# One layer step: short convolution, HGRN2 recurrence and top-4 mixture of experts

A Trainium2 kernel in raw Bass, and a series of changes to it. Each change is traced through the code, then its result is given.

The kernel runs a mixer on 320 token rows and then adds the output of 32 routed experts to the rows held in `xb`. A round serves 64 slots per expert: PE gathers the chosen rows, multiplies them with gate, up and down matrices that SP streams through `ring`, and scatters the result back, while ACT and DVE copy, split and combine the values in `ps`. Expert loops have two unrolled experts and six trips of five, and buffers such as `eh` and `PT` rotate over five places. Each engine has its own instruction stream, and the order between them comes from counting semaphores. Many of these start with a credit of `START`, which is 1, so on them a wait of the form `n + 1 + START` means that item n is finished.

## The inputs

The reference program's inputs, by name, type and shape:

~~~text
x_prompt: float32 [1, 256, 1024]
x_sample: float32 [8, 8, 1024]
state_conv: float32 [1, 8, 2, 512]
state_hgrn: float32 [1, 8, 4, 128, 128]
lb_logits: float32 [2, 512]
norm_mix_w: float32 [1, 1024]
w_in: float32 [1, 1024, 3584]
conv_w: float32 [1, 3, 512]
conv_b: float32 [1, 512]
gnorm_w: float32 [1, 512]
w_out: float32 [1, 1024, 1024]
norm_ffn_w: float32 [1, 1024]
router_w: float32 [1, 1024, 32]
router_b: float32 [1, 32]
w_gate: float32 [1, 32, 1024, 1024]
b_gate: float32 [1, 32, 1024]
w_up: float32 [1, 32, 1024, 1024]
b_up: float32 [1, 32, 1024]
w_down: float32 [1, 32, 1024, 1024]
b_down: float32 [1, 32, 1024]
final_norm_w: float32 [1024]
~~~

## The kernel

This version passes the check below. Parts that the changes do not touch are left out, as marked.

~~~python
import concourse.bass as bass
from concourse import mybir
from contextlib import ExitStack
def hybrid_shortconv_hgrn2_moe_step(nc, A):
    f32, bf16, u8 = mybir.dt.float32, mybir.dt.bfloat16, mybir.dt.uint8
    i32, u32 = mybir.dt.int32, mybir.dt.uint32
    ALU, ACT, AX = mybir.AluOpType, mybir.ActivationFunctionType, mybir.AxisListType
    D = 1024
    KT = D // 128
    NP, NSEQ, LS = 256, 8, 8
    NT = NP + NSEQ * LS
    TOK = [(0, 128), (128, 128), (256, 64)]
    NH = 4
    E = 32
    SLOTS = 64
    ROUNDS = NT // SLOTS
    HALF = D // 2
    WIDE = [D, D, HALF]
    TOPK = 4
    LIMIT, ALPHA, EPS = 7.0, 1.702, 1e-6
    NLEV = 7
    NR = 16
    W_CHUNK = {"f": (2, 8), "q": (4, 6), "i": (6, 10), "g": (8, 12), "cg": (10, 2), "vc": (12, 4), "bg": (14, 0)}
    L_S0, L_BIAS, L_WOUT = 0, 18, 20
    LPE = 12
    MATS = 3 * E
    GROUP_AT = (8, 12, 0, 4, 16)
    NG_ = len(GROUP_AT)
    SLOTS_IN_RING = 4 * NG_
    FIRST = 2
    PER_LOOP = NG_
    LOOPS = (E - FIRST) // PER_LOOP
    ML = 3 * PER_LOOP
    I_GATE, I_UP, I_DOWN = [0] + [3 * j - 1 for j in range(1, E)], [1] + [3 * j for j in range(1, E)], [3 * j + 4 for j in range(E - 1)] + [MATS - 1]
    BEFORE_LOOP = I_GATE[FIRST]
    HALVES_TO, HALVES_FROM = 12, MATS - 12
    def matrix_of(i):
        for m, at in enumerate((I_GATE, I_UP, I_DOWN)):
            if i in at:
                return at.index(i), m
    def used_after(at, j):
        return 4 * (at[j] + 1)
    def buf(j):
        return j % PER_LOOP
    def loads_of(g):
        return len(range(g, MATS, NG_))
    def ring_value(L):
        special = (L_S0, L_S0 + 1, L_S0 + NR, L_S0 + NR + 1, L_BIAS, L_BIAS + 1)
        return 16 * sum(1 for q in range(L % NR, L + 1, NR) if q not in special)
    UNITS = ([("f", h) for h in range(NH)] + [("q", h) for h in range(NH)]
             + [("i", b) for b in range(3)] + [("g", h) for h in range(NH)]
             + [("cg", c) for c in range(NH)] + [("vc", c) for c in range(NH)] + [("bg", c) for c in range(NH)])
    UIDX = {u: n for n, u in enumerate(UNITS)}
    UNITS_OF = [(len(UNITS) + 1) // 2, len(UNITS) // 2]
    STEPS = ([("lev", l, p) for l in range(NLEV + 1) for p in range(2)] + [("pause",), ("cross",)] + [("o", h) for h in range(NH)]
             + [("ss", h) for h in range(NH)] + [("ktok",), ("stp",)] + [("sts", p) for p in range(2)])
    STEPS[10:10] = [("s0q", p) for p in range(2)]
    SCHED = []
# ... lines 59 to 65 left out
    LGB = [5, 0, 1]
    LAST = [0, 6, 3]
    def load_done(L):
        for kind, (l0, _) in W_CHUNK.items():
            if l0 <= L < l0 + 2:
                return 1 + (UIDX[(kind, 2)] if kind == "i" else UIDX[(kind, 2 * (L - l0) + 1)])
    ctx = ExitStack()
    with ctx:
        def sb(name, shape, dt=f32):
            return ctx.enter_context(nc.sbuf_tensor(name, shape, dt))
        def sem(name):
            return ctx.enter_context(nc.semaphore(name))
# ... lines 78 to 80 left out
        RT = sb("RT", [128, 2560])
# ... lines 82 to 129 left out
        PT = [R4[:, at:at + NT // 2].bitcast(bf16) for at in (1920, 2080, 2240, 1536, 1696)]
# ... lines 131 to 166 left out
        P = sb("P", [128, 4, 2 * SLOTS], bf16)
        eh = sb("eh", [128, PER_LOOP, SLOTS], bf16)
        PTLast = sb("PTLast", [128, NT])
        ps = ctx.enter_context(nc.psum_tensor("ps", [128, 8, 512], f32))
# ... lines 171 to 175 left out
        constIn, maskInSem, parIn, routerIn, histIn = sem("const_in"), sem("mask_in"), sem("par_in"), sem("router_in"), sem("hist_in")
        s0In, biasIn = sem("s0_in"), sem("bias_in")
        s0Out, stOut, tailOut, yOut = sem("s0_out"), sem("state_out"), sem("tail_out"), sem("y_out")
        parMM, histMM, xTMM, projMM, levMM, oMM = sem("par_mm"), sem("hist_mm"), sem("xT_mm"), sem("proj_mm"), sem("lev_mm"), sem("o_mm")
        s0qMM, s0qOut = sem("s0q_mm"), sem("s0q_out")
        ssMM, kTokMM, stPMM, stSMM, tailMM = sem("ss_mm"), sem("ktok_mm"), sem("stp_mm"), sem("sts_mm"), sem("tail_mm")
        woutMM, x2TMM, lgMM, posMM = sem("wout_mm"), sem("x2T_mm"), sem("lg_mm"), sem("pos_mm")
        wUsed = sem("w_used")
        xgMM, gtMM, xgTMM, hidTMM, scatMM = sem("xg_mm"), sem("gt_mm"), sem("xgT_mm"), sem("hidT_mm"), sem("scat_mm")
        unitOut = [sem(f"unit_out{n}") for n in range(2)]
        ssqDone, rootDone, expDone = sem("ssq_done"), sem("root_done"), sem("lbexp_done")
        gSig, crossOut, oSq, oRoot = sem("gsig"), sem("cross_out"), sem("osq"), sem("oroot")
        kTokOut, tailTOut = sem("ktok_out"), sem("tailT_out")
# ... lines 189 to 198 left out
                                                         sem("mask_out"))
        prep, gatesDone, aDone, uDone, tDone = sem("prep"), sem("gates_done"), sem("a_done"), sem("u_done"), sem("t_done")
        hidDone, xgTOut, accDone = sem("hid_done"), sem("xgT_out"), sem("acc_done")
        posShift, finDone, normed = sem("pos_shift"), sem("fin_done"), sem("normed")
        finScale, fnwIn, ptLastOut = sem("fin_scale"), sem("fnw_in"), sem("pt_last_out")
        yHigh, yRest, yMid, yLow = sem("y_high"), sem("y_rest"), sem("y_mid"), sem("y_low")
        aloneP, aloneV, aloneT, aloneA, aloneS = sem("alone_pool"), sem("alone_dve"), sem("alone_pe"), sem("alone_act"), sem("alone_sp")
        warm = sem("warm")
        busyOut = sem("busy_out")
        identIn, foldOut, foldMM, finFoldMM, earlyP = sem("ident_in"), sem("fold_out"), sem("fold_mm"), sem("fin_fold_mm"), sem("early_p")
        rwOut = sem("rw_out")
        lgPartMM, lgPartOut = sem("lg_part_mm"), sem("lg_part_out")
        vSelDone, s0Scaled, tailIn, biasDone, biasPart, biasRest, ehDone = (sem("vsel_done"), sem("s0_scaled"), sem("tail_in"),
# ... lines 212 to 219 left out
        def slot_k(L, cols):
            return ring[:, L % NR, :].rearrange("p (k n) -> p k n", n=cols)
# ... lines 222 to 225 left out
        START = 1
        def bank(h):
            return 2 + 2 * (h % 2) + h // 2
        def credit(eng, *sems):
            for s in sems:
                eng.sem_inc(s, START)
        def count_of_rounds(eng):
            return eng.value_load(roundsT[0:1, :], min_val=1, max_val=ROUNDS)
        def further_rounds(eng, one_round, close_round=lambda r: None, rounds=None, ending=lambda: None):
            rounds = count_of_rounds(eng) if rounds is None else rounds
            with eng.If(rounds < 2):
                ending()
                eng.nop()
            with eng.Else():
                close_round(0)
                with eng.Fori(1, ROUNDS) as r:
                    with eng.If(rounds > r):
                        one_round(r)
                        close_round(r)
                        eng.nop()
                    with eng.Else():
                        eng.nop()
                ending()
                eng.nop()
        block = ctx.enter_context(nc.Block())
        @block.sync
        def _(sp):
            def load_matrix(i, e, m):
                g = i % NG_
                at = GROUP_AT[g]
                sp.dma_start(ring[:, at:at + 4, :].rearrange("p s n -> p (s n)"), w_exp[m][e]).then_inc(groupIn[g], 16)
                sp.sem_inc(lateIn[g], 16)
            def load_half(i, e, m, half):
# ... lines 259 to 262 left out
            def load_quarter(i, e, m, n, arrived):
                sp.dma_start(ring[:, GROUP_AT[i % NG_] + n, :], w_exp[m][e, :, 2 * D * n:2 * D * n + 2 * D]).then_inc(arrived, 16)
            def load_in(L, col):
                sp.dma_start(slot_k(L, 256), w_in[:, :, 256 * col:256 * col + 256]).then_inc(ringIn[L % NR], 16)
# ... lines 267 to 284 left out
            for m in range(3):
                for part in range(4):
                    sp.dma_start(biasRaw[32 * part:32 * part + 32, D * m:D * m + D], b_exp[m]).then_inc(biasIn, 16)
            for c in range(4):
                sp.wait_ge(projMM, load_done(L_WOUT + c - NR))
# ... lines 290 to 302 left out
            load_matrix(2, *matrix_of(2))
            sp.wait_ge(woutMM, 3)
            load_matrix(3, *matrix_of(3))
            load_half(4, *matrix_of(4), 1)
            for i in range(NG_, MATS):
                e, m = matrix_of(i)
                used = lambda n: 4 * (i - NG_) + n + START
                if i < HALVES_TO or i >= HALVES_FROM:
                    sp.wait_ge(wUsed, used(2))
                    load_half(i, e, m, 0)
                    if i == MATS - 1:
                        sp.wait_ge(wUsed, used(3))
                        load_quarter(i, e, m, 2, lateIn[i % NG_])
                        sp.wait_ge(wUsed, used(4))
                        load_quarter(i, e, m, 3, endIn)
                    else:
                        sp.wait_ge(wUsed, used(4))
                        load_half(i, e, m, 1)
                else:
                    sp.wait_ge(wUsed, used(4))
                    load_matrix(i, e, m)
            sp.wait_ge(roundsDone, 1)
            NEXT = MATS - NG_ + 2
            def all_loads(r):
                for i in range(BEFORE_LOOP):
                    sp.wait_ge(wUsed, r * (LPE * E) + 4 * max(0, i - NG_ + 1) + START)
                    load_matrix(i, *matrix_of(i))
                with sp.Fori(0, LOOPS) as it:
                    for i in range(BEFORE_LOOP, BEFORE_LOOP + ML):
                        sp.wait_ge(wUsed, r * (LPE * E) + it * (4 * ML) + (4 * (i - NG_ + 1) + START))
                        j, m = matrix_of(i)
                        load_matrix(i, it * PER_LOOP + j, m)
                sp.wait_ge(wUsed, r * (LPE * E) + 4 * (MATS - NG_) + START)
                load_matrix(MATS - 1, E - 1, 2)
                sp.sem_inc(endIn, 16)
                sp.wait_ge(wUsed, r * (LPE * E) + 4 * NEXT + START)
                sp.sem_inc(aloneS, 1)
            yp = A["y_prompt"][0].rearrange("(b p) d -> b p d", p=128)
            ys = A["y_sample"].rearrange("s t d -> (s t) d")
            def outputs():
                sp.wait_ge(wUsed, 4 * NEXT + START)
                sp.dma_start(fnw[0], A["final_norm_w"].partition_broadcast(128)).then_inc(fnwIn, 16)
                for half in range(2):
                    w = A["final_norm_w"][HALF * half:HALF * half + HALF]
                    sp.dma_start(fnw[2][64 * half:64 * half + 64], w.partition_broadcast(64)).then_inc(fnwIn, 16)
                for b in range(2):
                    sp.wait_ge(finDone, b + 1)
                    sp.dma_start(yp[b], yout[:, b, :]).then_inc(yOut, 16)
                sp.wait_ge(finDone, 3)
                for half in range(2):
                    sp.dma_start(ys[:, HALF * half:HALF * half + HALF], yout[64 * half:64 * half + 64, 2, 0:HALF]).then_inc(yOut, 16)
# ... lines 354 to 359 left out
        def _(pool):
# ... lines 361 to 367 left out
            for p in range(2):
                pool.tensor_tensor(vSel[p], v[:, 2, 128 * p:128 * p + 128].unsqueeze(1).broadcast_to([128, 4, 128]),
                                   seqMask[:, 0:4].unsqueeze(2).broadcast_to([128, 4, 128]), ALU.mult).then_inc(vSelDone, 1)
            for n in range(2):
                pool.wait_ge(unitOut[n], UNITS_OF[n])
# ... lines 373 to 375 left out
            def pick(value, par):
                pool.sem_inc(aloneP, 1)
                pool.tensor_copy(eh[:, par, :], expCol[:, value].broadcast_to([128, SLOTS])).then_inc(ehDone, 1)
            pool.wait_ge(tailIn, 1)
            def one_round(r):
                pool.wait_ge(ehDone, r * (E + 1) + START)
                pool.wait_ge(wUsed, r * (LPE * E) + START)
                pick(slice(0, 1), buf(0))
                for j in range(FIRST):
                    pick(slice(j + 1, j + 2), buf(j + 1))
                with pool.Fori(0, LOOPS) as it:
                    for j in range(FIRST, FIRST + PER_LOOP):
                        pool.wait_ge(wUsed, r * (LPE * E) + (it * (LPE * PER_LOOP) + used_after(I_GATE, j - 1)) + START)
                        pick(bass.ds(it * PER_LOOP + (j + 1), 1), buf(j + 1))
            one_round(0)
# ... lines 391 to 393 left out
        def _(act):
# ... lines 395 to 470 left out
            def keep_turned():
                act.wait_ge(x2TMM, 2)
                act.wait_ge(lgPartMM, 1)
                act.activation(x2T.rearrange("p k t -> p (k t)"), ps[:, 6:8, :].rearrange("p a n -> p (a n)"), ACT.Copy)\
                    .then_inc(x2TOut, 1)
            def keep_parts(b):
                act.wait_ge(lgPartMM, b + 1)
                if b:
                    act.wait_ge(lgMM, b)
                act.activation(lgPart, ps[:, 1, 0:128], ACT.Copy).then_inc(lgPartOut, 1)
            def square2(b):
                act.wait_ge(x2Done, b + 1)
                if b == 2:
                    act.wait_ge(h2Parts, 1)
                act.activation(h2f[:, b % 2, 0:WIDE[b]], xb[b], ACT.Square, accum_out=st[:, 9 + b:10 + b]).then_inc(ssq2Done, 1)
            def root2(b):
# ... lines 487 to 492 left out
                act.activation(st[:, 12 + b:13 + b], total, ACT.Sqrt, bias=epsT[:], scale=1.0 / D).then_inc(root2Done, 1)
            def part(b, p):
                act.wait_ge(resid if p else normed, b + 1)
                act.activation(h2p[p][b], h2f[:, b % 2, 0:WIDE[b]], ACT.Copy).then_inc(partDone, 1)
            def exps(b):
                act.wait_ge(mxDone, b + 1)
                act.activation(ex[:, b, :], lg[:, b, 0:4], ACT.Exp).then_inc(exDone, 1)
            def bring_table(func, n):
                act.wait_ge(warm, n)
                act.activation(st[:, 22:23], epsT[:], func).then_inc(warm, 1)
# ... lines 503 to 518 left out
            act.wait_ge(tailMM, 1)
            act.activation(tailT[0:18, :], ps[0:18, 7, :], ACT.Copy).then_inc(tailTOut, 1)
            act.wait_ge(tailTOut, 1)
            act.dma_start(A["new_conv_prompt"][0, 0], tailT[0:2, :]).then_inc(tailOut, 16)
            act.dma_start(A["new_conv_sample"][0].rearrange("b w c -> (b w) c"), tailT[2:18, :]).then_inc(tailOut, 16)
            def one_round(r):
                p0, e0 = r * (E + 1), r * E
                def keep_rows(m, split):
                    act.wait_ge(xgMM, m + 1 + START)
                    act.wait_ge(xgTMM, m + START)
                    act.wait_ge(yLow, split + START)
                    act.activation(xgs, ps[:, 3, :], ACT.Copy).then_inc(xgOut, 1)
                def keep_slots(m, scattered, par):
                    act.wait_ge(gtMM, m + 1 + START)
                    act.wait_ge(scatMM, scattered + START)
                    act.activation(PT[par], ps[:, 5, 0:NT], ACT.Copy).then_inc(gtOut, 1)
                def sigmoid(e):
                    act.wait_ge(aDone, e + 1 + START)
                    act.wait_ge(hidDone, e + START)
                    act.activation(gs, ga, ACT.Sigmoid, scale=ALPHA).then_inc(sigDone, 1)
                def keep_hidden(e):
                    act.wait_ge(hidTMM, e + 1 + START)
                    act.activation(hidT, ps[:, 4, :], ACT.Copy).then_inc(hidTOut, 1)
                keep_rows(p0, e0)
                keep_slots(p0, e0 * 3, buf(0))
                if isinstance(r, int):
                    for b in range(3):
                        exps(b)
                    bring_table(ACT.Sigmoid, 2)
                sigmoid(e0)
                keep_rows(p0 + 1, e0)
                keep_hidden(e0)
                keep_slots(p0 + 1, e0 * 3, buf(1))
                def experts(it, these):
                    for j in these:
                        e = e0 + (it * PER_LOOP + j)
                        m = p0 + (it * PER_LOOP + (j + 1))
                        before = e0 + (it * PER_LOOP + (j - 1))
                        sigmoid(e)
                        keep_rows(m, before)
                        keep_slots(m, before * 3, buf(j + 1))
                        act.wait_ge(wUsed, r * (LPE * E) + it * (LPE * PER_LOOP) + used_after(I_DOWN, j - 1) + START)
                        act.wait_ge(scatMM, before * 3 + START)
                        act.activation(ysb[0], ps[:, 2, :], ACT.Copy).then_inc(yHigh, 1)
                        keep_hidden(e)
                        act.wait_ge(yRest, before + 1 + START)
                        act.activation(ysb[1], yrest, ACT.Copy).then_inc(yMid, 1)
                experts(0, range(1, FIRST))
                with act.Fori(0, LOOPS) as it:
                    experts(it, range(FIRST, FIRST + PER_LOOP))
                act.wait_ge(gtOut, p0 + E + START)
                act.wait_ge(scatMM, e0 * 3 + START)
                act.activation(PTLast[:], PT[buf(E - 1)], ACT.Copy).then_inc(ptLastOut, 1)
                act.wait_ge(wUsed, (r + 1) * (LPE * E) + START)
                act.wait_ge(xgTOut, p0 + (E + 1) + START)
                act.activation(yLast, ps[:, 2, :], ACT.Copy).then_inc(yHigh, 1)
                act.sem_inc(yMid, 1)
            def norms():
                bring_table(ACT.Sqrt, 3)
                for b in range(3):
                    act.wait_ge(accDone, 3 * (E - 1) + b + 1 + START)
                    if b:
                        act.wait_ge(finSq, b)
                    act.activation(junk2[:, 0:WIDE[b]], xb[b], ACT.Square, accum_out=st[:, b:b + 1]).then_inc(finSq, 1)
                    if b < 2:
                        act.wait_ge(finSq, b + 1)
                        total = st[:, b:b + 1]
                    else:
                        act.wait_ge(finFoldMM, 1)
                        total = ps[:, 5, 0:1]
                    act.activation(st[:, 3 + b:4 + b], total, ACT.Sqrt, bias=epsT[:], scale=1.0 / D).then_inc(finRoot, 1)
            def close_round(r):
                act.wait_ge(accDone, (r + 1) * (3 * E) + START)
                act.sem_inc(aloneA, 1)
            one_round(0)
            act.wait_ge(roundsDone, 1)
            further_rounds(act, one_round, close_round, ending=norms)
        @block.vector
        def _(dve):
            count = {}
            def did(ins, s=step):
                ins.then_inc(s, 1)
                count[s.name] = count.get(s.name, 0) + 1
                return s, count[s.name]
            def need(*done):
                for s, n in done:
                    dve.wait_ge(s, n)
            credit(dve, posShift, prep, gatesDone, yRest, yLow, aDone, uDone, tDone, hidDone, xgTOut, accDone)
            TT, TS, STT = dve.tensor_tensor, dve.tensor_scalar, dve.scalar_tensor_tensor
            did(dve.memset(epsT[:], EPS), epsOut)
            dve.memset(busy, 1.0).then_inc(busyOut, 1)
            did(dve.memset(u[:, :, 0:2], 0.0))
            did(dve.memset(comb[:], 0.0))
# ... lines 612 to 617 left out
            LB, CW, CB, GN, NM, NF, NG = 0, 8, 20, 24, 28, 36, 44
            def norm_columns(b):
                t0, n = TOK[b]
                dve.wait_ge(xTMM, b + 1)
                if b < 2:
                    TT(hT[:, :, t0:t0 + n], ps[:, 2 + 2 * b:4 + 2 * b, :].rearrange("p a (k t) -> p (a k) t", t=128),
                       par[:, NM:NM + 8].unsqueeze(2).broadcast_to([128, 8, n]), ALU.mult).then_inc(hTOut, 1)
                else:
                    TT(hT[:, :, t0:t0 + n].rearrange("p (h c) t -> p h c t", h=2), ps[:, 6, :].rearrange("p (c h t) -> p h c t", c=4, h=2),
# ... lines 627 to 772 left out
            WB = [0, 2, 4]
            def add_mixer(b):
                dve.wait_ge(woutMM, b + 1)
                mixed = ps[:, WB[b]:WB[b] + 2, :].rearrange("p a n -> p (a n)") if b < 2 else ps[:, WB[b], :]
                TT(xb[b], xb[b], mixed, ALU.add).then_inc(x2Done, 1)
            def keep_turned(b):
                dve.wait_ge(x2TMM, b + 1)
                if b == 0:
                    dve.tensor_copy(x2T, ps[:, 6:8, :].rearrange("p a (k t) -> p (a k) t", t=128)).then_inc(x2TOut, 1)
                else:
                    dve.wait_ge(lgPartMM, 2)
                    dve.tensor_copy(x2T[:, :, 0:64].rearrange("p (h c) t -> p h c t", h=2),
                                    ps[:, 6, :].rearrange("p (c h t) -> p h c t", c=4, h=2)).then_inc(x2TOut, 1)
            def norm_rows(b):
                dve.wait_ge(root2Done, b + 1)
                need(did(dve.reciprocal(st[:, 15 + b:16 + b], st[:, 12 + b:13 + b])))
                dve.wait_ge(x2Done, b + 1)
                TS(h2f[:, b % 2, 0:WIDE[b]], xb[b], st[:, 15 + b:16 + b], None, ALU.mult).then_inc(normed, 1)
            def remainder(b, p):
                hf = h2f[:, b % 2, 0:WIDE[b]]
                dve.wait_ge(partDone, 2 * b + 1 + p)
                if p == 0:
                    dve.wait_ge(normed, b + 1)
                    TT(hf, hf, h2p[0][b], ALU.subtract).then_inc(resid, 1)
                else:
                    dve.wait_ge(resid, b + 1)
                    TT(h2p[2][b], hf, h2p[1][b], ALU.subtract).then_inc(h2Parts, 1)
            def choose(b):
                four = [128, TOPK, E]
                dve.wait_ge(lgMM, b + 1)
                need(did(STT(lg[:, b, :], ps[:, LGB[b], E * b:E * b + E], st[:, 15 + b:16 + b], rb[:], ALU.mult, ALU.add)))
                need(did(dve.max(mx[:, b, :], lg[:, b, :])))
                need(did(dve.max_index(mi[:, b, :], mx[:, b, :], lg[:, b, :])))
                need(did(TT(oh[:, b], expId.unsqueeze(1).broadcast_to(four), mi[:, b, 0:4].unsqueeze(2).broadcast_to(four),
                            ALU.is_equal)))
                dve.tensor_reduce(sel[:, b, :], oh[:, b].rearrange("p k e -> p e k"), AX.X, ALU.max).then_inc(selDone, 1)
            def lower(b):
                did(TS(lg[:, b, 0:4], mx[:, b, 0:4], mx[:, b, 0:1], None, ALU.subtract), mxDone)
# ... lines 811 to 814 left out
            def place(b):
                dve.wait_ge(posMM, max(b + 1, 2))
                dve.wait_ge(selDone, b + 1)
                need(did(STT(posm[:, b, 0:E], ps[:, 5, 128 + E * b:128 + E * b + E], 1.0, sel[:, b, :], ALU.add, ALU.mult), posOut))
                return spread(b, slice(0, 1))
# ... lines 820 to 838 left out
            remainder(1, 1)
            add_mixer(2)
            place(0)
            place(1).then_inc(earlyP, 1)
            keep_turned(2)
            norm_rows(2)
            remainder(2, 0)
            choose(2)
            remainder(2, 1)
            dve.wait_ge(xgMM, START)
            dve.wait_ge(gtMM, START)
            place(2).then_inc(prep, 1)
            for b in range(3):
                lower(b)
            dve.wait_ge(posOut, 3)
            dve.wait_ge(stOut, 16)
            def count_rounds():
                need(did(dve.tensor_reduce(cmax[0:1, :], ps[0:1, 5, 256:256 + E], AX.X, ALU.max)))
                need(did(TS(st[0:1, 0:8], roundStart[0:1, :], cmax[0:1, 0:1], None, ALU.is_lt)))
                need(did(dve.tensor_reduce(cmax[0:1, :], st[0:1, 0:8], AX.X, ALU.add)))
                did(dve.tensor_copy(roundsT[0:1, :], cmax[0:1, :]), roundsDone)
            def one_round(r):
# ... lines 861 to 867 left out
                def keep_gates(m, col, par):
                    dve.tensor_copy(gates[:, par, :], comb[:, :, col].rearrange("p b o -> p (b o)")).then_inc(gatesDone, 1)
                def gathered(m):
                    dve.wait_ge(xgTMM, m + 1 + START)
                    TT(xgT.rearrange("p (c a s) -> p c a s", c=4, a=2),
                       ps[:, 3, :].rearrange("p (c a s) -> p c a s", c=4, a=2),
                       par[:, NG:NG + 8].rearrange("p (a c) -> p c a", a=2).unsqueeze(3).broadcast_to([128, 4, 2, SLOTS]),
                       ALU.mult).then_inc(xgTOut, 1)
                def add_rows(m0, e, par, banks=(6, 6, 6)):
                    dve.wait_ge(gatesDone, m0 + 1 + START)
                    for b in range(3):
                        dve.wait_ge(scatMM, e * 3 + (b + 1) + START)
                        dve.wait_ge(accDone, e * 3 + b + START)
                        rows = ps[:, banks[b]:banks[b] + 2, :].rearrange("p a n -> p (a n)") if b < 2 else ps[:, banks[b], :]
                        STT(xb[b], rows, gates[:, par, b:b + 1], xb[b], ALU.mult, ALU.add).then_inc(accDone, 1)
                def split_rows(e):
                    dve.wait_ge(yHigh, e + 1 + START)
                    dve.wait_ge(yMid, e + START)
                    TT(yrest, ps[:, 2, :], ysb[0], ALU.subtract).then_inc(yRest, 1)
                    dve.wait_ge(yMid, e + 1 + START)
                    dve.wait_ge(yRest, e + 1 + START)
                    TT(ysb[2], yrest, ysb[1], ALU.subtract).then_inc(yLow, 1)
                if not isinstance(r, int):
                    dve.wait_ge(prep, p0 + START)
# ... lines 892 to 906 left out
                def gate_up(e, m, col, j, used, rows=()):
                    prepare(m, col)
                    if rows:
                        add_rows(*rows)
                    dve.wait_ge(wUsed, used + used_after(I_GATE, j) + START)
                    TS(ga, ps[:, 0, :], LIMIT, None, ALU.min).then_inc(aDone, 1)
                    dve.wait_ge(aDone, e + 1 + START)
                    dve.wait_ge(sigDone, e + 1 + START)
                    TT(gt, ga, gs, ALU.mult).then_inc(tDone, 1)
                    dve.wait_ge(wUsed, used + used_after(I_UP, j) + START)
                    dve.wait_ge(hidTMM, e + START)
                    TS(gu, ps[:, 1, :], LIMIT, -LIMIT, ALU.min, ALU.max).then_inc(uDone, 1)
                    dve.wait_ge(tDone, e + 1 + START)
                    dve.wait_ge(uDone, e + 1 + START)
                    STT(hid, gu, 1.0, gt, ALU.add, ALU.mult).then_inc(hidDone, 1)
                    keep_gates(m, col, buf(j + 1))
                    gathered(m)
                gate_up(e0, p0 + 1, slice(1, 2), 0, r * (LPE * E))
                def experts(it, these):
                    for j in these:
                        e = e0 + (it * PER_LOOP + j)
                        m = p0 + (it * PER_LOOP + (j + 1))
                        col = slice(j + 1, j + 2) if isinstance(it, int) else bass.ds(it * PER_LOOP + (j + 1), 1)
                        rows = (p0 + (it * PER_LOOP + (j - 2)), e0 + (it * PER_LOOP + (j - 2)), buf(j - 2)) if j > 1 else ()
                        gate_up(e, m, col, j, r * (LPE * E) + it * (LPE * PER_LOOP), rows)
                        split_rows(e0 + (it * PER_LOOP + (j - 1)))
                experts(0, range(1, FIRST))
                with dve.Fori(0, LOOPS) as it:
                    experts(it, range(FIRST, FIRST + PER_LOOP))
                add_rows(p0 + (E - 2), e0 + (E - 2), buf(E - 2))
                dve.wait_ge(yHigh, e0 + E + START)
                dve.sem_inc(yLow, 1)
                dve.sem_inc(yRest, 1)
                add_rows(p0 + (E - 1), e0 + (E - 1), buf(E - 1), LAST)
            rounds = []
            one_round(0)
            def scales():
                dve.wait_ge(fnwIn, 48)
# ... lines 945 to 950 left out
        @block.tensor
        def _(pe):
            MM, TR = pe.matmul, pe.transpose
            credit(pe, wUsed, xgMM, gtMM, xgTMM, hidTMM, scatMM)
            def keep_busy(n):
                for _ in range(n):
                    MM(ps[:, 1, :], busy[:, 0:128], busy[:, 128:640], start=True, stop=True)
            pe.wait_ge(busyOut, 1)
            keep_busy(8)
            pe.wait_ge(identIn, 16)
            pe.wait_ge(parIn, 16)
            TR(ps[:, 0, 0:52], parRows[:], ident[0:52, 0:52]).then_inc(parMM, 1)
            def sum_halves(column, out):
# ... lines 964 to 985 left out
            def own_and_cross(h):
                return scAll[:, 448 * h:448 * h + 512].rearrange("p (a two t) -> p two a t", a=2, two=2)[:, 0]
# ... lines 988 to 1120 left out
            def wout(b, k_tiles):
                t0, n = TOK[b]
                for k in k_tiles:
                    L = L_WOUT + k // 2
                    w = slot_k(L, D)[:, k % 2, :]
                    if b == 0 and k % 2 == 0:
                        pe.wait_ge(ringIn[L % NR], ring_value(L))
                    for half in range(2):
                        dst = ps[0:n, 2 * b + half, :] if b < 2 else ps[64 * half:64 * half + 64, 4, :]
                        ins = MM(dst, mixT[:, k, t0:t0 + n], w[:, 512 * half:512 * half + 512], start=(k == 0), stop=(k == KT - 1))
                if k == KT - 1:
                    ins.then_inc(woutMM, 1)
            def turn_x2(b):
                pe.wait_ge(x2Done, b + 1)
                if b:
                    pe.wait_ge(x2TOut, b)
                for k in range(WIDE[b] // 128):
                    ins = TR(ps[:, 6 + k // 4, 128 * (k % 4):128 * (k % 4) + 128], xb[b][:, 128 * k:128 * k + 128], ident)
                ins.then_inc(x2TMM, 1)
            def logit_parts(b):
                pe.wait_ge(x2TOut, b + 1)
# ... lines 1142 to 1148 left out
            def sum_logits(b):
                pe.wait_ge(lgPartOut, b + 1)
                pe.wait_ge(foldOut, 2)
                MM(ps[:, LGB[b], E * b:E * b + E], lgPart, fours[:], start=True, stop=True).then_inc(lgMM, 1)
            def logits(b):
                t0, n = TOK[b]
                pe.wait_ge(x2TOut, b + 1)
                pe.wait_ge(rwOut, 1)
                for k in range(KT):
                    for at in range(0, 128, n):
                        ins = MM(ps[at:at + n, LGB[b], E * b:E * b + E], x2T[:, k, 0:n], rw[:, k, :], start=(k == 0), stop=(k == KT - 1))
                ins.then_inc(lgMM, 1)
            def positions(b):
                t0, n = TOK[b]
                pe.wait_ge(selDone, b + 1)
                if b == 2:
                    pe.wait_ge(posOut, 2)
                for a in range(b):
                    MM(ps[:, 5, 128 + E * b:128 + E * b + E], onesb[:], sel[:, a, :], start=(a == 0), stop=False)
                for at in range(0, 128, n):
                    ins = MM(ps[at:at + n, 5, 128 + E * b:128 + E * b + E], trib[0:n, 0:n], sel[0:n, b, :], start=(b == 0), stop=True)
                if b == 2:
                    for a, (_, na) in enumerate(TOK):
                        ins = MM(ps[:, 5, 256:256 + E], onesb[0:na, :], sel[0:na, a, :], start=(a == 0), stop=(a == 2))
                ins.then_inc(posMM, 1)
            def in_fours(ap):
                return ap.rearrange("p (q c) -> p q c", c=4)
            def half_of(ap, half):
                return ap.rearrange("p (q a c) -> p a q c", a=2, c=4)[:, half]
            def gather_block(b):
                pe.wait_ge(h2Parts, b + 1)
                for part in range(3):
                    for half in range(2):
                        to = ps[64 * half:64 * half + 64, 3, :]
                        if b < 2:
                            ins = MM(in_fours(to), P[:, b, 0:SLOTS], half_of(h2p[part][b], half), start=(b == 0 and part == 0), stop=False)
                        else:
                            for at in range(2):
                                ins = MM(in_fours(to[:, 256 * at:256 * at + 256]), P[:, 2 + at, 0:SLOTS],
                                         half_of(h2p[part][2], half), start=False, stop=(part == 2 and at == 1))
                return ins
            pe.wait_ge(mixDone, NH)
            pe.wait_ge(unitOut[0], UNITS_OF[0])
            pe.wait_ge(unitOut[1], UNITS_OF[1])
            def stay_busy(n):
                for _ in range(n):
                    MM(ps[:, 2, :].rearrange("p (n t) -> p n t", n=4), onesb[:], onesb[:].unsqueeze(1).broadcast_to([128, 4, 128]),
                       start=True, stop=True)
            wout(0, range(KT))
            pe.wait_ge(stPOut, 1)
            pe.wait_ge(stSOut, NH)
            wout(1, range(KT // 2))
            turn_x2(0)
            wout(1, range(KT // 2, KT))
# ... lines 1203 to 1217 left out
            sum_halves(st[:, 11:12], ps[:, 4, 0:1]).then_inc(foldMM, 1)
            stay_busy(2)
            logits(2)
            pe.wait_ge(earlyP, 1)
            gather_block(0)
            gather_block(1)
            stay_busy(2)
            positions(2)
            stay_busy(5)
            pe.wait_ge(biasDone, 1)
            def one_round(r):
                p0, e0 = r * (E + 1), r * E
                def gather(m):
                    pe.wait_ge(prep, m + 1 + START)
                    pe.wait_ge(xgTOut, m + START)
                    if not isinstance(m, int) or m > 0:
                        gather_block(0)
                        gather_block(1)
                    gather_block(2).then_inc(xgMM, 1)
# ... lines 1237 to 1248 left out
                def scatter(b, e, m, par):
                    t0, n = TOK[b]
                    if b == 0:
                        pe.wait_ge(yLow, e + 1 + START)
                        pe.wait_ge(yMid, e + 1 + START)
                        pe.wait_ge(gtOut, m + 1 + START)
                    pe.wait_ge(accDone, e * 3 + b + START)
                    if n == 64:
                        pe.sem_inc(aloneT, 1)
                    for part in range(3):
                        for half in range(2):
                            to = ps[:, 6 + half, :] if b < 2 else ps[64 * half:64 * half + 64, 6, :]
                            ins = MM(to, PT[par][64 * half:64 * half + 64, t0:t0 + n],
                                     ysb[part][64 * half:64 * half + 64, :], start=(part == 0), stop=(part == 2))
                    ins.then_inc(scatMM, 1)
                def product(mat, lhs, i, it, par, between=(), operand=None):
                    shape, cols = (in_fours, half_of) if mat < 2 else (lambda ap: ap, lambda ap, half: ap[:, 512 * half:512 * half + 512])
                    for half in range(2):
                        MM(shape(ps[64 * half:64 * half + 64, mat, :]), eh[:, par, :], cols(bias3[:, mat, :], half),
                           start=True, stop=False)
                    if operand:
                        pe.wait_ge(*operand)
                    g = i % NG_
                    at = GROUP_AT[g]
                    arrived = r * (16 * loads_of(g)) + it * (16 * ML // NG_) + 16 * (i // NG_) + 16
                    for k in range(KT):
                        if k == 0:
                            pe.wait_ge(groupIn[g], arrived)
                        if k == 4:
                            pe.wait_ge(lateIn[g], arrived)
                        if k == 6 and i == MATS - 1:
                            pe.wait_ge(endIn, r * 16 + 16)
                        w = ring[:, at + k // 2, D * (k % 2):D * (k % 2) + D]
                        for half in range(2):
                            ins = MM(shape(ps[64 * half:64 * half + 64, mat, :]), lhs(k), cols(w, half),
                                     start=False, stop=(k == KT - 1))
                        if k % 2:
                            ins.then_inc(wUsed, 1)
                            if k // 2 < len(between):
                                between[k // 2]()
                def fourth(ap, c):
                    return ap.rearrange("p (q j) -> p j q", j=4)[:, c, :]
# ... lines 1291 to 1293 left out
                if isinstance(r, int):
                    stay_busy(1)
                turn(p0)
                if isinstance(r, int):
                    stay_busy(3)
                def gate_up(e, m, j, it, between=()):
                    pe.wait_ge(ehDone, m + 1 + START)
                    pe.wait_ge(xgTOut, m + 1 + START)
                    pe.wait_ge(aDone, e + START)
                    product(0, half_c(xgT), I_GATE[j], it, buf(j), between)
                    pe.wait_ge(uDone, e + START)
                    product(1, half_c(xgT), I_UP[j], it, buf(j))
                    gather(m + 1)
                def down(e, j, it, between):
                    pe.wait_ge(yRest, e + START)
                    product(2, half_c(hidT), I_DOWN[j], it, buf(j), between, operand=(hidTOut, e + 1 + START))
                def turn_hidden(e):
                    pe.wait_ge(hidDone, e + 1 + START)
                    pe.wait_ge(hidTOut, e + START)
                    for c in range(4):
                        ins = TR(ps[:, 4, 128 * c:128 * c + 128], fourth(hid, c), ident)
                    ins.then_inc(hidTMM, 1)
# ... lines 1316 to 1319 left out
                def experts(it, these):
                    for j in these:
                        e, m = e0 + (it * PER_LOOP + j), p0 + (it * PER_LOOP + j)
                        before = e0 + (it * PER_LOOP + (j - 1))
                        after = p0 + (it * PER_LOOP + (j + 1))
                        e2, m2 = e0 + (it * PER_LOOP + (j - 2)), p0 + (it * PER_LOOP + (j - 2))
                        gate_up(e, m, j, it, [lambda: None] + [lambda b=b: scatter(b, e2, m2, buf(j - 2)) for b in range(3)] if j > 1 else [])
                        down(before, j - 1, it, [lambda: turn_gates(after), lambda: turn(after)])
                        turn_hidden(e)
                experts(0, range(1, FIRST))
                with pe.Fori(0, LOOPS) as it:
                    experts(it, range(FIRST, FIRST + PER_LOOP))
                down(e0 + (E - 1), E - 1, 0, [lambda b=b: scatter(b, e0 + (E - 2), p0 + (E - 2), buf(E - 2)) for b in range(3)])
                pe.wait_ge(ptLastOut, r + 1)
                pe.wait_ge(yHigh, e0 + E + START)
                pe.wait_ge(xgTOut, p0 + (E + 1) + START)
                for b, (t0, n) in enumerate(TOK):
                    if b == 1:
                        pe.wait_ge(accDone, (e0 + (E - 1)) * 3 + START)
                    for half in range(2):
                        to = ps[:, LAST[b] + half, :] if b < 2 else ps[64 * half:64 * half + 64, LAST[b], :]
                        ins = MM(to, PTLast[64 * half:64 * half + 64, t0:t0 + n], yLast[64 * half:64 * half + 64, :],
                                 start=True, stop=True)
                    ins.then_inc(scatMM, 1)
            def close_round(r):
                p0, e0 = r * (E + 1), r * E
                pe.wait_ge(yMid, e0 + E + START)
                pe.wait_ge(yRest, e0 + E + START)
                pe.wait_ge(accDone, (e0 + E) * 3 + START)
                pe.wait_ge(gtOut, p0 + (E + 1) + START)
                pe.sem_inc(aloneT, 1)
# ... lines 1351 to 1357 left out
_IN = ["x_prompt", "x_sample", "state_conv", "state_hgrn", "w_in", "w_out", "router_w", "router_b", "w_gate", "b_gate",
       "w_up", "b_up", "w_down", "b_down", "final_norm_w"]
_ROWS = ["lb_logits", "conv_w", "conv_b", "gnorm_w", "norm_mix_w", "norm_ffn_w"]
_OUT = [("y_prompt", (1, 256, 1024)), ("y_sample", (8, 8, 1024)), ("new_conv_prompt", (1, 1, 2, 512)),
        ("new_hgrn_prompt", (1, 1, 4, 128, 128)), ("new_conv_sample", (1, 8, 2, 512)),
        ("new_hgrn_sample", (1, 8, 4, 128, 128))]
def _constants():
    import numpy as np
    p = np.arange(128)
    slots = np.tile(np.arange(1, 65), 2)
# ... lines 1368 to 1375 left out
def kernel(**inputs):
# ... lines 1377 to 1385 left out
    aps = {n: nc.dram_tensor("in_" + n, a.shape, mybir.dt.from_np(a.dtype), kind="ExternalInput").ap()
           for n, a in arrays.items()}
    for n, shape in _OUT:
        aps[n] = nc.dram_tensor(n, shape, mybir.dt.float32, kind="ExternalOutput").ap()
# ... lines 1390 to 1393 left out
~~~

## The check

Each version is built for the chip and then run in the instruction-level simulator with its race detector on. The run must end, and the outputs must be finite and agree with the reference within bounds. A version can fail by a data race (a PSUM bank conflict among them), a semaphore race, a deadlock, NaN or inf, wrong values, a read of memory that it has not written, or a refusal by the build. The simulator fills memory that was never written with NaN and refuses most reads of bytes that still belong to an earlier tile.

## Change 1, to the kernel above

~~~diff
--- before.py
+++ after.py
@@ -336,7 +336,6 @@
                 load_matrix(MATS - 1, E - 1, 2)
                 sp.sem_inc(endIn, 16)
                 sp.wait_ge(wUsed, r * (LPE * E) + 4 * NEXT + START)
-                sp.sem_inc(aloneS, 1)
             yp = A["y_prompt"][0].rearrange("(b p) d -> b p d", p=128)
             ys = A["y_sample"].rearrange("s t d -> (s t) d")
             def outputs():
@@ -589,7 +588,7 @@
                     act.activation(st[:, 3 + b:4 + b], total, ACT.Sqrt, bias=epsT[:], scale=1.0 / D).then_inc(finRoot, 1)
             def close_round(r):
                 act.wait_ge(accDone, (r + 1) * (3 * E) + START)
-                act.sem_inc(aloneA, 1)
+                act.nop()
             one_round(0)
             act.wait_ge(roundsDone, 1)
             further_rounds(act, one_round, close_round, ending=norms)
~~~

The change removes SP's `sem_inc` on `aloneS` at the end of `all_loads` and puts a `nop` in place of ACT's `sem_inc` on `aloneA` in `close_round`. Two things are to be checked: whether no wait in the kernel depends on the counts of `aloneS` or `aloneA`, and whether the `wUsed` and `accDone` waits before these places hold back what follows them.

`aloneS` is raised by SP and `aloneA` by ACT, each at a line that the diff edits. The waits that order a round name other counts: SP's loads wait on `wUsed`, its outputs on `wUsed` and `finDone`, Pool on `ehDone` and `wUsed`, and ACT, DVE and PE on counts raised by the work itself, such as `yLow`, `hidDone` and `accDone`. The two lines feed none of these.

`sp.wait_ge(wUsed, r * (LPE * E) + 4 * NEXT + START)` stays, at 384r + 373. A round in `further_rounds` closes with `eng.nop()`, so an instruction still stands behind it, and the next round's first load needs 384(r + 1) + 1.

ACT's wait asks for 96(r + 1) + 1: one credit and three adds by DVE for each of 32 experts per round. After a further round the 95 to 97 awaited in `norms` are old values, so this wait holds back the `Square` of `xb`. It keeps its place in ACT's stream, now before `act.nop()`, which raises no count that anything could take for completion.

Verdict: it passes the check.

Result: the version passed the check.

## Change 2, on top of change 1

~~~diff
--- before.py
+++ after.py
@@ -202,7 +202,7 @@
         posShift, finDone, normed = sem("pos_shift"), sem("fin_done"), sem("normed")
         finScale, fnwIn, ptLastOut = sem("fin_scale"), sem("fnw_in"), sem("pt_last_out")
         yHigh, yRest, yMid, yLow = sem("y_high"), sem("y_rest"), sem("y_mid"), sem("y_low")
-        aloneP, aloneV, aloneT, aloneA, aloneS = sem("alone_pool"), sem("alone_dve"), sem("alone_pe"), sem("alone_act"), sem("alone_sp")
+        aloneP, aloneV, aloneT = sem("alone_pool"), sem("alone_dve"), sem("alone_pe")
         warm = sem("warm")
         busyOut = sem("busy_out")
         identIn, foldOut, foldMM, finFoldMM, earlyP = sem("ident_in"), sem("fold_out"), sem("fold_mm"), sem("fin_fold_mm"), sem("early_p")
@@ -570,7 +570,7 @@
                 act.activation(PTLast[:], PT[buf(E - 1)], ACT.Copy).then_inc(ptLastOut, 1)
                 act.wait_ge(wUsed, (r + 1) * (LPE * E) + START)
                 act.wait_ge(xgTOut, p0 + (E + 1) + START)
-                act.activation(yLast, ps[:, 2, :], ACT.Copy).then_inc(yHigh, 1)
+                act.activation(yLast[:, 0:256], ps[:, 2, 0:256], ACT.Copy).then_inc(yHigh, 1)
                 act.sem_inc(yMid, 1)
             def norms():
                 bring_table(ACT.Sqrt, 3)
@@ -933,8 +933,9 @@
                 with dve.Fori(0, LOOPS) as it:
                     experts(it, range(FIRST, FIRST + PER_LOOP))
                 add_rows(p0 + (E - 2), e0 + (E - 2), buf(E - 2))
-                dve.wait_ge(yHigh, e0 + E + START)
-                dve.sem_inc(yLow, 1)
+                dve.wait_ge(wUsed, (r + 1) * (LPE * E) + START)
+                dve.wait_ge(xgTOut, p0 + (E + 1) + START)
+                dve.tensor_copy(yLast[:, 256:512], ps[:, 2, 256:512]).then_inc(yLow, 1)
                 dve.sem_inc(yRest, 1)
                 add_rows(p0 + (E - 1), e0 + (E - 1), buf(E - 1), LAST)
             rounds = []
@@ -1296,8 +1297,8 @@
                 if isinstance(r, int):
                     stay_busy(3)
                 def gate_up(e, m, j, it, between=()):
-                    pe.wait_ge(ehDone, m + 1 + START)
-                    pe.wait_ge(xgTOut, m + 1 + START)
+                    pe.wait_ge(ehDone, m + START)
+                    pe.wait_ge(xgTOut, m + START)
                     pe.wait_ge(aDone, e + START)
                     product(0, half_c(xgT), I_GATE[j], it, buf(j), between)
                     pe.wait_ge(uDone, e + START)
@@ -1331,6 +1332,7 @@
                 down(e0 + (E - 1), E - 1, 0, [lambda b=b: scatter(b, e0 + (E - 2), p0 + (E - 2), buf(E - 2)) for b in range(3)])
                 pe.wait_ge(ptLastOut, r + 1)
                 pe.wait_ge(yHigh, e0 + E + START)
+                pe.wait_ge(yLow, e0 + E + START)
                 pe.wait_ge(xgTOut, p0 + (E + 1) + START)
                 for b, (t0, n) in enumerate(TOK):
                     if b == 1:
~~~

The change splits the last copy into `yLast` between ACT and DVE, adds a PE wait on `yLow`, lowers two wait counts in PE's `gate_up`, and drops two semaphores. Two things are to be checked: whether both halves of `yLast` are written before the last scatter reads them, and whether `gate_up` starts its products only after the `eh` and `xgT` they read are written.

ACT's copy writes `yLast[:, 0:256]` and raises `yHigh`; DVE's writes `yLast[:, 256:512]` and raises `yLow`. In round 0 PE waits for both at 33. `yLow` has one credit, 31 increments from `split_rows` and one from the copy, so the last scatter finds both halves written.

Pool waits for `ehDone` at 1 before its first `pick`, so that value stands before any pick, and pick m raises the count to m + 2. For expert 0, m is 0 and `pe.wait_ge(ehDone, m + START)` asks for 1. `xgTOut` and `aDone` at 1 are DVE's credits. All three waits pass with `pick(slice(0, 1), buf(0))` unfinished, and `product` opens with the bias matmul on `eh[:, par, :]`, `par` 0. PE's read of `eh` and Pool's write of it have no order.

`xgT` is left open in the same way, but `lhs(k)` comes behind the bias matmuls. The two copies also read `ps` bank 2 from two engines with no wait between them, but only after the last expert.

Verdict: it fails with a data race.

Result: the version failed with a data race.

~~~text
RaceCondition: Single-core race (core 0)
READ(eh) without proper synchronization with prior op WRITE(eh) which is Pool instruction #14, but this READ is only synchronized with Pool instructions through #13.
Prior Instruction I-644 :  PL TensorCopy out=[dt.bfloat16@eh_set:[[320, 128], [1, 64]]] in=[dt.float32@consts_set+512:[[594, 128], [0, 64]]]  update:S[eh_done]++1
Current Instruction I-4005 :  PE Matmult wait:S[a_done]>=1 out=[dt.float32@ps_set:[[4096, 64], [1, 512]]] in=[dt.bfloat16@R4_set:[[5312, 128], [8, 128], [1, 4]], dt.bfloat16@eh_set:[[320, 128], [1, 64]]] start_tensor_calc=True stop_tensor_calc=False tile_size=(128, 64) tile_position=(0, 0) 
~~~

## Change 3, to the kernel above

~~~diff
--- before.py
+++ after.py
@@ -1191,9 +1191,9 @@
             pe.wait_ge(unitOut[0], UNITS_OF[0])
             pe.wait_ge(unitOut[1], UNITS_OF[1])
             def stay_busy(n):
-                for _ in range(n):
-                    MM(ps[:, 2, :].rearrange("p (n t) -> p n t", n=4), onesb[:], onesb[:].unsqueeze(1).broadcast_to([128, 4, 128]),
-                       start=True, stop=True)
+                for at in list(range(0, 512, 256)) * n:
+                    MM(ps[:, 2, at:at + 256].rearrange("p (n t) -> p n t", n=2), onesb[:],
+                       onesb[:].unsqueeze(1).broadcast_to([128, 2, 128]), start=True, stop=True)
             wout(0, range(KT))
             pe.wait_ge(stPOut, 1)
             pe.wait_ge(stSOut, NH)
~~~

The change makes `stay_busy` issue two matmuls of 256 columns where it issued one of 512, both into `ps` bank 2. Two things are to be checked: whether bank 2 holds no open accumulation or unread result whenever `stay_busy` runs, and whether each output slice matches the shape of its broadcast `onesb` operand.

`wout(1, ...)` writes banks 2 and 3 and ends with `stop=(k == KT - 1)` before the first printed `stay_busy`; the next group in bank 2 is the down product, whose bias matmul has `start=True`. ACT reads `ps[:, 2, :]` in a round only after `wUsed` counts that product.

The old matmul wrote all 512 columns of bank 2 on 128 partitions. The new pair writes columns 0 to 255 and 256 to 511 of the same partitions, at the same points of PE's stream and behind the same waits. The Trainium skill's page "PSUM — Partial Sum Buffer" states that a first matmul clears the bits of the whole 2 KiB bank in the quadrants it writes. Each half therefore clears exactly what the single matmul cleared, and touches no other bank. The order against the other engines is unchanged.

`list(range(0, 512, 256)) * n` gives 2n entries, 0 and 256 in turn. The slice of 256 columns becomes [128, 2, 128], and `onesb` is broadcast to [128, 2, 128]. The two shapes agree, and each output of 1024 bytes lies in one bank.

Verdict: it passes the check.

Result: the version passed the check.

## Change 4, to the kernel above

~~~diff
--- before.py
+++ after.py
@@ -547,8 +547,8 @@
                     bring_table(ACT.Sigmoid, 2)
                 sigmoid(e0)
                 keep_rows(p0 + 1, e0)
+                keep_slots(p0 + 1, e0 * 3, buf(1))
                 keep_hidden(e0)
-                keep_slots(p0 + 1, e0 * 3, buf(1))
                 def experts(it, these):
                     for j in these:
                         e = e0 + (it * PER_LOOP + j)
@@ -954,7 +954,8 @@
             credit(pe, wUsed, xgMM, gtMM, xgTMM, hidTMM, scatMM)
             def keep_busy(n):
                 for _ in range(n):
-                    MM(ps[:, 1, :], busy[:, 0:128], busy[:, 128:640], start=True, stop=True)
+                    for at in range(128, 640, 128):
+                        MM(ps[:, 1, at - 128:at], busy[:, 0:128], busy[:, at:at + 128], start=True, stop=True)
             pe.wait_ge(busyOut, 1)
             keep_busy(8)
             pe.wait_ge(identIn, 16)
@@ -1304,7 +1305,7 @@
                     pe.wait_ge(uDone, e + START)
                     product(1, half_c(xgT), I_UP[j], it, buf(j))
                     gather(m + 1)
-                def down(e, j, it, between):
+                def down(e, j, it, between=()):
                     pe.wait_ge(yRest, e + START)
                     product(2, half_c(hidT), I_DOWN[j], it, buf(j), between, operand=(hidTOut, e + 1 + START))
                 def turn_hidden(e):
~~~

The change moves ACT's first `keep_slots(p0 + 1, ...)` ahead of `keep_hidden(e0)`, cuts each `keep_busy` matmul into four, and gives `down` a default for `between`. Two things are to be checked: whether the `gtMM` count that `keep_slots` awaits can be reached before `keep_hidden(e0)` has run, and whether nothing in `ps` bank 1 depends on the `has_written` bits that `keep_busy` clears.

In round 0 `keep_slots(p0 + 1, ...)` waits for `gtMM` at 3 and `scatMM` at 1, the latter PE's credit. The `turn_gates` calls in `experts` start with `after` = p0 + 2, inside `down(e0, ...)`, and so feed the next count; the count of 3 belongs to slots turned before `experts`.

PE's waits on `hidTOut` decide whether it needs `keep_hidden(e0)` earlier. `turn_hidden(e0)` asks for `e + START`, which is 1 and stands before `keep_hidden(e0)` raises 2. The value 2 is first asked by the `operand` of `down(e0, ...)`, in `experts`. So `gtMM` gets to 3 with `keep_hidden(e0)` still to come, and ACT then runs it in time for that `down`. `PT[1]` and `hidT` keep their own counts, `gtOut` and `hidTOut`.

`keep_busy(8)` follows `busyOut`. Its four slices cover the old 512 columns of bank 1 with columns 128 to 639 of `busy`, and every `start=True` clears the bits of that same bank, as the old matmul did. Later groups there, such as `wout(0, ...)`, `logits(2)` and `product(1, ...)`, open with a start of their own.

Verdict: it passes the check.

Result: the version passed the check.

## Change 5, on top of change 1

~~~diff
--- before.py
+++ after.py
@@ -202,7 +202,7 @@
         posShift, finDone, normed = sem("pos_shift"), sem("fin_done"), sem("normed")
         finScale, fnwIn, ptLastOut = sem("fin_scale"), sem("fnw_in"), sem("pt_last_out")
         yHigh, yRest, yMid, yLow = sem("y_high"), sem("y_rest"), sem("y_mid"), sem("y_low")
-        aloneP, aloneV, aloneT, aloneA, aloneS = sem("alone_pool"), sem("alone_dve"), sem("alone_pe"), sem("alone_act"), sem("alone_sp")
+        aloneP, aloneV, aloneT = sem("alone_pool"), sem("alone_dve"), sem("alone_pe")
         warm = sem("warm")
         busyOut = sem("busy_out")
         identIn, foldOut, foldMM, finFoldMM, earlyP = sem("ident_in"), sem("fold_out"), sem("fold_mm"), sem("fin_fold_mm"), sem("early_p")
@@ -1331,6 +1331,7 @@
                 down(e0 + (E - 1), E - 1, 0, [lambda b=b: scatter(b, e0 + (E - 2), p0 + (E - 2), buf(E - 2)) for b in range(3)])
                 pe.wait_ge(ptLastOut, r + 1)
                 pe.wait_ge(yHigh, e0 + E + START)
+                pe.wait_ge(yLow, e0 + E + START)
                 pe.wait_ge(xgTOut, p0 + (E + 1) + START)
                 for b, (t0, n) in enumerate(TOK):
                     if b == 1:
~~~

The change stops allocating `aloneA` and `aloneS` and adds a PE wait on `yLow` before the last scatter of a round. Two things are to be checked: whether DVE can bring `yLow` to `e0 + E + START` without needing anything PE issues after that wait, and whether no remaining instruction names `aloneA` or `aloneS`.

In round r, `e0` is 32r and PE now waits for `yLow` at e0 + 33. DVE credits one, `split_rows` adds one for each of experts 0 to 30, and `dve.sem_inc(yLow, 1)` adds the thirty-second, so round 0 ends at 33.

Ahead of that `sem_inc`, DVE adds the rows of expert 30. This needs the `scatMM` of `scatter(b, e0 + (E - 2), ...)`, which PE issues inside the last `down`, before the new wait. DVE then awaits `yHigh`, raised by ACT's copy into `yLast`; that copy needs `wUsed` at 384(r + 1) + 1, completed by the last matmul of the same `down`, and `xgTOut`, raised by DVE's `gathered`. What PE issues after the wait is the scatter of expert 31, first needed by `add_rows(p0 + (E - 1), ...)`, behind the `sem_inc`. No circle forms.

The version it starts from has `act.nop()` where `aloneA` was raised and no longer has the line for `aloneS`. Three names now receive three semaphores, and `aloneP` in `pick` and `aloneT` in `scatter` still find theirs.

Verdict: it passes the check.

Result: the version passed the check.

## Change 6, to the kernel above

~~~diff
--- before.py
+++ after.py
@@ -1176,8 +1176,11 @@
             def half_of(ap, half):
                 return ap.rearrange("p (q a c) -> p a q c", a=2, c=4)[:, half]
             def gather_block(b):
-                pe.wait_ge(h2Parts, b + 1)
+                if b < 2:
+                    pe.wait_ge(h2Parts, b + 1)
                 for part in range(3):
+                    if b == 2:
+                        pe.wait_ge(*((partDone, 5), (partDone, 6), (h2Parts, 3))[part])
                     for half in range(2):
                         to = ps[64 * half:64 * half + 64, 3, :]
                         if b < 2:
~~~

The change replaces the single `h2Parts` wait of `gather_block(2)` with one wait before each part, on `partDone` 5, `partDone` 6 and `h2Parts` 3. Two things are to be checked: whether each of these counts implies that the `h2p` part read next is written, and whether ACT and DVE can reach all three counts without the end of `gather_block(2)`.

ACT's `part(b, p)` writes `h2p[p][b]` and raises `partDone`; DVE's `remainder(b, p)` awaits that count at `2 * b + 1 + p`. For block 2 this makes 5 the end of `part(2, 0)` and 6 the end of `part(2, 1)`, which itself waits for `resid` at 3 from `remainder(2, 0)`. `remainder(2, 1)` writes `h2p[2][2]` and raises `h2Parts` to 3. In `gather_block(2)` part 0 reads `h2p[0][2]` behind 5, part 1 reads `h2p[1][2]` behind 6, and part 2 reads `h2p[2][2]` behind `h2Parts` 3. Each wait names the count raised by the writer of the part read next.

`gather(m)` first waits for `prep` at m + 2. For m = 0 that is the increment on `place(2)`, which DVE issues after `remainder(2, 1)`, so `partDone` 6 has already been passed. `remainder(2, 1)` precedes `dve.wait_ge(xgMM, START)` too, and that asks only for PE's credit of 1. The increment on `xgMM` at the end of `gather_block(2)` feeds none of the three counts. In later gathers the counts still stand, so no wait blocks.

Verdict: it passes the check.

Result: the version passed the check.

## Change 7, on top of change 4

~~~diff
--- before.py
+++ after.py
@@ -547,8 +547,8 @@
                     bring_table(ACT.Sigmoid, 2)
                 sigmoid(e0)
                 keep_rows(p0 + 1, e0)
+                keep_hidden(e0)
                 keep_slots(p0 + 1, e0 * 3, buf(1))
-                keep_hidden(e0)
                 def experts(it, these):
                     for j in these:
                         e = e0 + (it * PER_LOOP + j)
@@ -913,6 +913,8 @@
                     dve.wait_ge(aDone, e + 1 + START)
                     dve.wait_ge(sigDone, e + 1 + START)
                     TT(gt, ga, gs, ALU.mult).then_inc(tDone, 1)
+                    if rows:
+                        add_rows(*rows)
                     dve.wait_ge(wUsed, used + used_after(I_UP, j) + START)
                     dve.wait_ge(hidTMM, e + START)
                     TS(gu, ps[:, 1, :], LIMIT, -LIMIT, ALU.min, ALU.max).then_inc(uDone, 1)
@@ -1305,7 +1307,7 @@
                     pe.wait_ge(uDone, e + START)
                     product(1, half_c(xgT), I_UP[j], it, buf(j))
                     gather(m + 1)
-                def down(e, j, it, between=()):
+                def down(e, j, it, between):
                     pe.wait_ge(yRest, e + START)
                     product(2, half_c(hidT), I_DOWN[j], it, buf(j), between, operand=(hidTOut, e + 1 + START))
                 def turn_hidden(e):
~~~

The change puts ACT's `keep_hidden(e0)` back before `keep_slots`, removes the default of `between`, and adds an `add_rows(*rows)` call after the `gt` product in DVE's `gate_up`. Two things are to be checked: whether each expert's scattered rows are added to `xb` exactly once, and whether each `accDone` count that `scatter` awaits marks the block whose bank it overwrites.

`gate_up` on DVE already runs `add_rows(*rows)` after `prepare`. The new call after `TT(gt, ga, gs, ALU.mult)` passes the same `rows`, and its waits on `scatMM` and `accDone` are already met. Each such expert's banks are therefore added twice, the second time from whatever banks 6 and 7 then hold. That is a fault in the values of `xb`, seen only in the outputs.

`accDone` starts at 1. At j = 2 the rows of expert 0 are due: the first call brings the count to 4, the second to 7. PE passes `turn_hidden` of expert 2 only after DVE's `hid`, behind both calls, so it enters j = 3 with 7 posted.

There `scatter` for expert 1, block 1, waits for `accDone` at 3 + 1 + 1 = 5, meant to mark DVE's add of block 0. The count of 7 lets it through at once. DVE's add of block 0 is released by `scatMM` 5, after PE's block 0, and reads bank 6 while PE writes block 1 into it. No count orders the two, so the engines meet in one bank before any output is compared.

Verdict: it fails with a data race.

Result: the version failed with a data race.

~~~text
PsumBankConflict: PSUM bank conflict (core 0): DVE READ(ps) and the earlier PE WRITE(ps) both use PSUM bank 6, partitions 0-31, and nothing orders them: the earlier instruction is PE instruction #1069 and engine DVE is only synchronized with PE instructions through #1060. Two engines may not access one 2048-byte PSUM bank within the same 32-partition quadrant at the same time, reads included and whether or not their bytes overlap (here partitions 0-127 on PE and 0-127 on DVE): the bank is one single-ported RAM per partition and the hardware does not arbitrate. On trn2 the NEFF runs to completion and NRT reports TRAINIUM_NC_ERROR_TYPE_PSUM_COLLISION (NRT_EXEC_COMPLETED_WITH_ERR, code 1004), a colliding read can return corrupted data and a colliding Activation or DVE write is mostly dropped; measured for every pairing of a PE write, an Activation read or write and a DVE read or write in one block, clean across quadrants and across banks. Order the two with a semaphore wait, or put them on different banks. (neuron-cc's scheduler fences such pairs, in a pass concourse does not run; Tile serializes the accesses to each PSUM bank.)
[cut]
~~~
